# Two transformer blocks with attention mixers, gated FFN and routed experts

A Trainium2 kernel in Tile, and a series of changes to it. Each change is traced through the code, then its result is given.

The kernel takes 256 tokens in two blocks of 128 through two transformer blocks: the first has two attention branches, a convolutional gated FFN and a gated embedding, the second has attention, convolution and pooling branches and 32 routed experts. TensorE multiplies into PSUM banks of tag `b`, many products being formed as three matmuls over high and low halves that `split` or `evac_split` makes. ScalarE and VectorE evacuate the banks and share the elementwise work with GpSimd, while weights stream in by DMA through tags such as `raw`, `w` and `ew`. The second block's mixer is traced as named steps listed in `ORDER`. Tile tracks data dependencies and slot reuse; `manual_schedule(engines={PE})` keeps TensorE in code order, and `after` and `act_set` add order edges without a semaphore.

## The inputs

The reference program's inputs, by name, type and shape:

~~~text
x: float32 [1, 256, 1024]
p: float32 [1, 1, 256, 256]
positions: int32 [1, 256]
w_in: float32 [1, 1024, 1952]
g_pre_mix: float32 [1, 1024]
g_q_lat: float32 [1, 256]
w_q_up: float32 [1, 256, 768]
g_kv_lat: float32 [1, 128]
w_kv_up: float32 [1, 128, 1024]
g_grp_sb: float32 [1, 512]
g_grp_mla: float32 [1, 512]
w_o: float32 [1, 1024, 1024]
g_post_mix: float32 [1, 1024]
g_pre_ffn: float32 [1, 1024]
w_up: float32 [1, 1024, 5632]
conv_w: float32 [1, 3, 5632]
conv_b: float32 [1, 5632]
w_down: float32 [1, 2816, 1024]
g_post_ffn: float32 [1, 1024]
w_ple: float32 [1, 256, 1024]
g_ple_gate: float32 [1, 1024]
w_ple_gate: float32 [1, 1024, 1024]
b_ple_gate: float32 [1, 1024]
g_post_ple: float32 [1, 1024]
c_2: float32 [1, 1024]
mod_w_2: float32 [1, 1024, 6144]
mod_b_2: float32 [1, 6144]
norm1_g_2: float32 [1, 1024]
w_in_2: float32 [1, 1024, 1736]
conv_k_2: float32 [1, 31, 256]
conv_b_2: float32 [1, 256]
conv_ln_g_2: float32 [1, 256]
conv_ln_b_2: float32 [1, 256]
q_norm_g_2: float32 [1, 256]
kv_norm_g_2: float32 [1, 128]
w_uq_2: float32 [1, 256, 8, 64]
w_uk_2: float32 [1, 128, 8, 64]
w_uv_2: float32 [1, 128, 8, 64]
pool_w_2: float32 [1, 4, 64, 64]
pool_scale_2: float32 [1, 256]
w_out_2: float32 [1, 1024, 1024]
norm2_g_2: float32 [1, 1024]
router_g_w_2: float32 [1, 1024, 4]
router_g_b_2: float32 [1, 4]
router_e_w_2: float32 [1, 1024, 4, 8]
router_e_b_2: float32 [1, 4, 8]
exp_w1_2: float32 [1, 32, 1024, 512]
exp_w3_2: float32 [1, 32, 1024, 512]
exp_w2_2: float32 [1, 32, 512, 1024]
final_g_2: float32 [1024]
~~~

## The kernel

This version passes the check below. Parts that the changes do not touch are left out, as marked.

~~~python
import math
from contextlib import ExitStack, nullcontext
import numpy as np
import concourse.bass as bass
import concourse.tile as tile
from concourse import mybir
from concourse._compat import with_exitstack
F32 = mybir.dt.float32
F32R = mybir.dt.float32r
BF16 = mybir.dt.bfloat16
I32 = mybir.dt.int32
AF = mybir.ActivationFunctionType
ALU = mybir.AluOpType
AX = mybir.AxisListType
PSUM = bass.MemoryType.PSUM
PE = mybir.EngineType.PE
P = 128
D = 1024
KC = D // P
SEQ = 256
NB = SEQ // P
FF = 2816
NF = FF // P
EPS = 1e-6
NEG = -1e30
GONE = -3e38
ROPE = 32
N_EXP = 32
HID = 512
CAP = 32
CONV2 = 31
N_A = 5
N_B = 3
N_C = 3
N_TAP = 12
NORM_ACT = {'d0': 1, 'd1': 1}
N_POOL = 0
N_2K = 5
N_1K = 6
N_PR = 6
OUT_G = ()
N_MP = 8
MOE_K = 2
X_AT = {(2, 9): 4, (31, 9): 1, (31, 10): 1}
LAST = 'y01 y12 x2 m02 y24 m24'
ORDER = 'qi0 kT0 qi1 kT1 ix0 ix1 cv0 li0 li1 cv1 ea ea lo0 lo1 ae lw ea ea ea va0 up eh el qk0 qk1 qk2 qk3 va1 d0 sm0 d1 po sm1 w3 e1 e2 c60 c61 w1 dT0 do0 c70 c71 c20 w2 dT1 c30 do1 tp e3 e4 e4 rl g1 c21 c31 c40 w0 ct e1 e1 c50 c51 c41 es es co'
W_AT = (2,)
MIX_ENG = 'VV VV'
SET_LATE = (0, 0)
PLE_LATE = 1
ORDER1 = 'qk2 z1 z0 la0 z2 la1 z3 v0 c0 mb ln0 c3 ln1 mw c1 lt0 p0 c2 p1 lt1 qk1 qr0 mq qr1 p2 qT0 qk3 kv p3 qT1 z6 sc0 z4 sc1 z7 z5 ma c6 c4 v1 c7 c5 gr em p6 F F p4 p7 p5 pT1 pT0 ss o0 o1 xa0 so0 xa1 wo2 wo3 so1 of x40 x50 x60 x70 yf0 x41 x51 fc wg x61 x71 yf1 F F F hF0 F F F hF1'
FM = 4
N_M1 = 8
N_M0 = 8
M_AT = (21,)
ORD = 'G0 g0 r0 G1 n0 g1 r1 F2 t0 k0 F2 q0 n1 t1 k1 q1'
EARLY = {}
RSQ_POOL = 1
INV_FREQ = [float(f) for f in np.float32(1.0) / np.power(np.float32(10000.0), np.arange(0, ROPE, 2, dtype=np.float32)
                                                       / np.float32(ROPE))]
@with_exitstack
def block_pair_kernel(ctx, tc, A, out, dbg=None):
    nc = tc.nc
    V, G, T = nc.vector, nc.gpsimd, nc.tensor
    class Scalar:
        def __init__(self):
            self.latest = []
        def __getattr__(self, name):
            def call(*a, **kw):
                i = getattr(nc.scalar, name)(*a, **kw)
                self.latest = self.latest[-7:] + [i]
                return i
            return call
    S = Scalar()
    ctx.enter_context(tc.manual_schedule(engines={PE}))
    def pool(name, bufs=1, stack=ctx, **kw):
        return stack.enter_context(tc.tile_pool(name=name, bufs=bufs, reuse_waits="tile", **kw))
# ... lines 78 to 91 left out
    NOSYNC = mybir.DependencyInfo(mybir.DependencyClass.NoSync, mybir.DependencyReason.DATA)
    ANY_SET = (AF.Copy, AF.Identity, AF.Square, AF.Relu, AF.Abs)
    tabled = {"set": None, "users": []}
    def act_set(name, late=False):
        ins = nc.scalar.preload_act_table_set(name).ins
        for u in tabled["users"] + ([i.ins for i in S.latest] if late else []):
            tc.add_manual_dep(ins, u.name, NOSYNC, reason="table set")
        tabled["set"], tabled["users"] = ins, []
    def act(dst, src, func, **kw):
        a = S.activation(dst, src, func, **kw)
        if func not in ANY_SET:
            tc.add_manual_dep(a.ins, tabled["set"].name, NOSYNC, reason="table set")
            tabled["users"].append(a.ins)
        return a
    def early(name):
        n = EARLY.get(name, 0)
        return tc.high_priority(offset=n) if n else nullcontext()
    TB = [slice(b * P, (b + 1) * P) for b in range(NB)]
    TBQ = [slice(c * P, (c + 1) * P) for c in range(4)]
    def bank(name):
        return psp.tile([P, 512], F32, tag="b", name=name)
    def tmp(name, cols=D, dt=F32):
        return tp.tile([P, D], dt, tag="t", name=name)[:, :cols]
    def small(name, cols=1, dt=F32):
        return sm.tile([P, cols], dt, tag=f"s{cols}", name=name)
    def load(dst, src):
        return nc.sync.dma_start(dst, src)
    def rows_of(src, n, parts=P, off=0):
        return bass.AP(tensor=src.tensor, offset=src.offset + off, ap=[[0, parts], [1, n]])
    def halves2(t):
        return [t[:, D * i:D * i + D] for i in range(2)]
    def halves(t):
        return [t[:, h] for h in H2]
    def bct(name):
        return bcp.tile([P, D], F32, tag="bc", name=name)
    def row_bc(src, n=D, name="bc"):
        t = bct(name)
        load(t[:, :n], rows_of(src, n))
        return t
    def dump(name, b, t):
        if dbg is not None and name in dbg:
            nc.sync.dma_start(dbg[name][0, TB[b], :], t)
    x = [xp.tile([P, D], F32, name=f"x{b}") for b in range(NB)]
    cols = cp.tile([P, P], F32, name="cols")
    load(cols, A["cols"])
    act_set("silu_and_others")
    def cv(nm, i, ps=slice(0, P)):
        return cols[ps, COL[nm] + i:COL[nm] + i + 1]
    jp = cp.tile([P, P], I32, name="jp")
    G.iota(jp, pattern=[[1, P]], base=0, channel_multiplier=-1)
    ident = cp.tile([P, P], F32, name="ident")
    V.tensor_scalar(ident, jp, 0.0, None, op0=ALU.is_equal)
    nhalf = cp.tile([P, 2], F32, name="nhalf")
    V.memset(nhalf, -0.5)
    eps_t = cp.tile([P, 1], F32, name="eps_t")
    V.memset(eps_t, EPS)
    ones = cp.tile([P, P], F32, name="ones")
    V.memset(ones, 1.0)
    negu = plp.tile([P, P], F32, name="negu")
    V.tensor_scalar(negu, jp, 0.0, -1.0, op0=ALU.is_le, op1=ALU.mult)
    negones = plp.tile([P, P], F32, name="negones")
    V.memset(negones, -1.0)
    mean512 = cp.tile([P, 1], F32, name="mean512")
    V.memset(mean512, 1.0 / 512)
    cbias = plp.tile([P, P], F32, name="cbias")
    V.tensor_scalar(cbias, jp, 0.0, NEG, op0=ALU.is_gt, op1=ALU.mult)
    PW = 16
    winv = cp.tile([P, 2], F32, name="winv")
    for i, wdt in enumerate((2, 4, 8, 16)):
        G.memset(winv[64 * (i % 2):64 * (i % 2) + 64, i // 2:i // 2 + 1], 1.0 / wdt)
    rcp = cp.tile([P, 2, PW], F32, name="rcp")
    G.iota(rcp[:, 0, :], pattern=[[1, PW]], base=1, channel_multiplier=0, allow_small_or_imprecise_dtypes=True)
    V.reciprocal(rcp[:, 0, :], rcp[:, 0, :])
    V.tensor_scalar(rcp[:, 1, :], rcp[:, 0, :], winv[:, 1:2], None, op0=ALU.max)
    V.tensor_scalar(rcp[:, 0, :], rcp[:, 0, :], winv[:, 0:1], None, op0=ALU.max)
    slots = cp.tile([P, CAP], F32, name="slots")
    G.iota(slots, pattern=[[1, CAP]], base=0, channel_multiplier=0, allow_small_or_imprecise_dtypes=True)
    before = cp.tile([P, P], F32, name="before")
    V.tensor_scalar(before, jp, 0.0, None, op0=ALU.is_gt)
    def after(ins, *others):
        for o in others:
            tc.add_manual_dep(ins.ins, o.ins.name, NOSYNC, reason="order")
    EE = G if RSQ_POOL else V
    def rsq(ms, name, cols=1, dst=None, eps=EPS):
        e = small(f"ep_{name}", cols)
        if len(ms) == 2:
            EE.tensor_scalar(e, ms[0], ms[1], eps, op0=ALU.add, op1=ALU.add)
        else:
# ... lines 180 to 183 left out
    def rsq_psum(ms, name, cols=1):
        e, r = small(f"ep_{name}", cols), small(f"rs_{name}", cols)
        act(e, ms, AF.Identity, bias=eps_t)
        G.tensor_tensor(r, e, nhalf[:, :cols], op=ALU.pow)
        return r
    def meansq(src, n, name, first=()):
        ss = small(f"ss_{name}")
        cols = src.shape[-1]
        junk = jkp.tile([P, D], BF16, tag="junk", name=f"junk_{name}")
# ... lines 193 to 197 left out
    def evac_split(dst, src):
        return S.copy(dst[0], src), V.tensor_sub(dst[1], src, dst[0].bitcast(F32))
    def pair_tile(name):
        return (ap_.tile([P, KC, SEQ], F32R, tag="ah", name=name + "_h"),
                ap_.tile([P, KC, SEQ], F32R, tag="al", name=name + "_l"))
    def norm_y(xb, gain, name, add=None, dst=None):
        r = rsq([meansq(xb[:, h], D, f"{name}{i}") for i, h in enumerate(H2)], name)
        y = dst if dst is not None else tmp(f"y_{name}")
# ... lines 206 to 212 left out
        return y
    def to_T(y, dst, b, name):
        for q in range(2):
            pt = bank(f"pt_{name}_{q}")
            for i in range(4):
                T.transpose(pt[:, i * P:(i + 1) * P], y[:, (4 * q + i) * P:(4 * q + i + 1) * P], ident)
            evac_split([d[:, 4 * q:4 * q + 4, TB[b]] for d in dst], pt.rearrange("p (c t) -> p c t", c=4))
    def mm3(o, l, r, start, stop):
        T.matmul(o, l[0], r[0], start=start, stop=False, skip_group_check=True)
        T.matmul(o, l[0], r[1], start=False, stop=False, skip_group_check=True)
        T.matmul(o, l[1], r[0], start=False, stop=stop, skip_group_check=True)
    def split(raw, name, shape, gain=None, eng=V, first=(), home=None, cuts=(0, None)):
        n = math.prod(shape)
        vs = []
        t_ = (home or wsp).tile([P, 2048], F32R, tag="mt" if home else "w", name=f"{name}_w")
        for i in range(2):
            v = t_[:, 1024 * i:1024 * i + n]
            if len(shape) == 2:
                v = v.rearrange("p (a b) -> p a b", a=shape[0])
            elif len(shape) == 3:
                v = v.rearrange("p (a b c) -> p a b c", a=shape[0], b=shape[1])
            vs.append(v)
        if gain is None:
            for c in (slice(*cuts[i:i + 2]) for i in range(len(cuts) - 1)):
                hi = S.copy(vs[0][:, c], raw[:, c])
                lo = eng.tensor_tensor(vs[1][:, c], raw[:, c], vs[0][:, c].bitcast(F32), op=ALU.subtract)
                for i, l in zip((hi, lo), first):
                    after(i, *l)
                    l[:] = [i]
        else:
            act(vs[0], raw, AF.Copy, scale=gain)
            V.scalar_tensor_tensor(vs[1], raw, gain, vs[0].bitcast(F32), op0=ALU.mult, op1=ALU.subtract)
        return vs
    def raw_tile(name):
        return wr.tile([P, 2048], F32, tag="raw", name=name)
    def packed(nm, i, n, off=0):
        a_ = A[nm]
        w_ = a_.shape[-1]
        return bass.AP(tensor=a_.tensor, offset=a_.offset + i * P * w_ + off, ap=[[w_, P], [1, n]])
    def raw_pk(nm, i, shape, name, parts=1):
        n = math.prod(shape)
        t = raw_tile(name)[:, :n]
        m = n // parts
        for j in range(parts):
            load(t[:, j * m:j * m + m], packed(nm, i, m, j * m))
        if len(shape) == 2:
            return t.rearrange("p (a b) -> p a b", a=shape[0])
        return t.rearrange("p (a b c) -> p a b c", a=shape[0], b=shape[1])
    def raw_rows(nm, i, name):
        return raw_pk(nm, i, (2, D), name)
    def tok_split(raw, n, name):
        return [split(raw[:, 4 * q:4 * q + 4, :], f"{name}_{q}", (4, n)) for q in range(2)]
    def tok_block(half, o, hT, b):
        for k in range(KC):
            mm3(o, [t[:, k, TB[b]] for t in hT], [t[:, k % 4, :] for t in half[k // 4]], k == 0, k == KC - 1)
    def tok_unit(raw, n, outs, hT, name):
        half = tok_split(raw, n, name)
        for b in range(NB):
            tok_block(half, outs[b], hT, b)
    def ch_unit(raw, o, hT, name, n=P, w=None, first=(), ks_=(range(KC),)):
        if w:
            for ks in ks_:
                for i, j in ((0, 0), (0, 1), (1, 0)):
                    for k in ks:
                        T.matmul(o, w[i][:, k, :], hT[j][:, k, :], start=(i == j == k == 0),
                                 stop=(i == 1 and k == KC - 1), skip_group_check=True)
            return
        w = split(raw, name, (KC, n), first=first)
        for k in range(KC):
            mm3(o, [t[:, k, :] for t in w], [t[:, k, :] for t in hT], k == 0, k == KC - 1)
    def row_unit(w, l, accs, first, last):
        for n in range(2):
            mm3(accs[n], l, [t[:, H2[n]] for t in w], first, last)
# ... lines 286 to 311 left out
    r1, eps1 = [cp.tile([P, NB], F32, name=nm) for nm in ("r1", "eps1")]
# ... lines 313 to 316 left out
    def w2k(n, name):
        return wk.tile([P, 512], F32, tag="w2k", name=name)[:, :n]
    def w1a(n, name):
        return wk.tile([P, SEQ], F32, tag="w1a", name=name, bufs=6)[:, :n]
    HALF = [slice(0, 64), slice(64, P)]
    qz = [atp.tile([P, 2, SEQ], F32, name=f"qz{par}") for par in range(2)]
    for par in range(2):
        G.memset(qz[par][HALF[1 - par]], 0.0)
    kT = atp.tile([P, 4, SEQ], F32, name="kT")
    vt = [atp.tile([P, 512], F32, name=f"v{b}") for b in range(NB)]
# ... lines 327 to 342 left out
    def qk_proj(u):
        for j in range(2):
            if (u, j) not in pqk:
                qk_mm(u, j)
        qk_ev(u)
# ... lines 348 to 363 left out
    r1_bc = atp.tile([P, SEQ], F32, name="r1_bc")
# ... lines 365 to 370 left out
    pos_i = atp.tile([P, NB], I32, name="pos_i")
    load(pos_i, A["positions"])
    cond = cp.tile([P, KC], F32, name="cond")
    act(cond, cols[:, COL["c_2"]:COL["c_2"] + KC], AF.Silu)
    mrow = [jkp.tile([P, 512], F32, name=f"mrow{r}") for r in range(3)]
    mod_b = A["mod_b_2"]
    def mod_bias():
        for r in range(3):
            load(mrow[r], bass.AP(tensor=mod_b.tensor, offset=mod_b.offset + 2048 * r, ap=[[512, 4], [0, 32], [1, 512]]))
    mbank, mahead, msum = {}, {}, {}
    M_PE = [(1, k) for k in range(N_M1)] + [(0, k) for k in range(N_M0, KC)] + [(2, k) for k in range(KC)]
    M_DVE = [(0, k) for k in range(N_M0)]
    mod_todo, dve_todo, dve_ready = list(M_PE), list(M_DVE), []
    def mod_load(p_, r, k):
        t_ = p_.tile([P, 2048], F32, tag="mt", name=f"r_mod{r}{k}")
        load(t_, packed("mod_w", KC * r + k, 2048))
        return t_
    def F_ahead(p_):
        for rk in mod_todo:
            if rk not in mahead:
                mahead[rk] = mod_load(p_, *rk)
                break
    def F(n=1):
        for r, k in [mod_todo.pop(0) for _ in range(min(n, len(mod_todo)))]:
            first_ = k == (N_M0 if r == 0 else 0)
            if first_:
                mbank[r] = bank(f"mod{r}")
            t_ = mahead.pop((r, k))
            last_ = not mod_todo or mod_todo[0][0] != r
            for g_ in range(4):
                T.matmul(mbank[r][32 * g_:32 * g_ + 32, :], cond[:, k:k + 1].to_broadcast([P, 32]),
                         t_[:, 512 * g_:512 * g_ + 512], start=first_, stop=last_, skip_group_check=True)
            if last_ and r < 2:
                V.tensor_add(mrow[r], mbank[r], mrow[r])
    def mod_ahead(p_):
        if dve_todo:
            r, k = dve_todo.pop(0)
            if r not in msum:
                msum[r] = p_.tile([P, 2048], F32, tag="mt", name=f"msum{r}")
            t_ = mod_load(p_, r, k)
            dve_ready.extend((r, k, t_, h) for h in H4)
    H4 = [slice(0, 1024), slice(1024, 2048)]
    def mod_part(n, *others):
        for r, k, t_, h in [dve_ready.pop(0) for _ in range(min(n, len(dve_ready)))]:
            if k == 0:
                i = V.tensor_scalar(msum[r][:, h], t_[:, h], cond[:, k:k + 1], None, op0=ALU.mult)
            else:
                i = V.scalar_tensor_tensor(msum[r][:, h], t_[:, h], cond[:, k:k + 1], msum[r][:, h], op0=ALU.mult,
                                           op1=ALU.add)
            after(i, *others)
    def mod_sum(r):
        mbank[r] = bank(f"mods{r}")
        for g_ in range(4):
            T.matmul(mbank[r][32 * g_:32 * g_ + 32, :], ones[:, 0:32], msum[r][:, 512 * g_:512 * g_ + 512], start=True,
                     stop=True, skip_group_check=True)
        mod_rows(r)
    def mod_rows(r, *before):
        after(V.tensor_add(mrow[r], mbank[r], mrow[r]), *before)
        if r != 1:
            nm, p0 = (A["norm1_g_2"], 64) if r == 0 else (A["norm2_g_2"], 0)
            nrow = tmp(f"nrow{r}", 512)
            for i in range(2):
                load(nrow[p0 + 32 * i:p0 + 32 * i + 32], rows_of(nm, 512, 32, 512 * i))
            ps_ = slice(p0, p0 + 64)
            V.scalar_tensor_tensor(mrow[r][ps_], mrow[r][ps_], 1.0, nrow[ps_], op0=ALU.add, op1=ALU.mult)
    def mod_bc(t_, r, g0, name):
        for i in range(2):
            g_ = g0 + i
            o = bank(f"mb_{name}{i}")
            T.matmul(o, ones[32 * g_:32 * g_ + 1, :], mrow[r][32 * g_:32 * g_ + 1, :], start=True, stop=True)
            S.copy(t_[i], o)
        return t_
    HR = ROPE // 2
    MAGIC, TWO_PI, C1, C2 = 12582912.0, 2.0 * math.pi, 6.28125, 0.001934051513671875
    C3 = TWO_PI - C1 - C2
    pos_f = atp.tile([P, NB], F32, name="pos_f")
    V.tensor_copy(pos_f, pos_i)
    freq = atp.tile([P, HR], F32, name="freq")
    for i in range(HR):
        G.memset(freq[:, i:i + 1], INV_FREQ[i])
    ang = atp.tile([P, NB, HR], F32, name="ang")
    for b in range(NB):
        V.tensor_scalar(ang[:, b, :], freq, pos_f[:, b:b + 1], None, op0=ALU.mult)
    trig = atp.tile([P, 2, NB, HR], F32, name="trig")
    for i, shift in ((0, math.pi / 2), (1, 0.0)):
        n_ = atp.tile([P, NB, HR], F32, name=f"trn{i}")
# ... lines 457 to 459 left out
        r_ = atp.tile([P, NB, HR], F32, name=f"trr{i}")
# ... lines 461 to 478 left out
    def causal0(t):
        v = t.rearrange("p (a q) -> p a q", q=P)[:, 0:3:2, :]
        G.affine_select(v, v, pattern=[[0, 2], [1, P]], compare_op=ALU.is_gt, fill=0.0, base=0, channel_multiplier=-1)
    zb, spt, aw, ob = {}, {}, {}, {}
    def sb_z(h):
# ... lines 484 to 487 left out
        t_ = wk.tile([P, 384], F32, tag="sbt", name=f"sbt{h}", bufs=5)
# ... lines 489 to 529 left out
    qlT = (atp.tile([P, 2, SEQ], F32R, name="qlT_h"), atp.tile([P, 2, SEQ], F32R, name="qlT_l"))
    kvT = (atp.tile([P, SEQ], F32R, name="kvT_h"), atp.tile([P, SEQ], F32R, name="kvT_l"))
    krT = atp.tile([P, SEQ], F32, name="krT")
    gql = atp.tile([P, 384], F32, name="gql")
    qm = [atp.tile([P, 4, SEQ], F32, name=f"qm{par}") for par in range(2)]
    km = [atp.tile([P, 4, SEQ], F32, name=f"km{par}") for par in range(2)]
    HALF = [slice(0, 64), slice(64, P)]
# ... lines 537 to 560 left out
    vm = [atp.tile([P, 512], F32, name=f"vm{b}") for b in range(NB)]
    mw = {}
    def mla_weights():
        wqv = raw_pk("w_q_up", 0, (2, 768), "r_wqup")
        wqn, wqr = [[t_[:, 1024 * i:1024 * i + 2 * n].rearrange("p (k n) -> p k n", k=2) for i in range(2)]
                    for t_, n in ((wsp.tile([P, 2048], F32R, tag="w", name="wqn"), 512),
                                  (wsp.tile([P, 2048], F32R, tag="w", name="wqr"), 256))]
# ... lines 568 to 578 left out
    def nope_out(dst, o, u):
        o = o.rearrange("p (c t) -> p c t", c=2)
        S.copy(dst[0][HALF[0], 2 * u:2 * u + 2, :], o[HALF[0]])
        V.tensor_copy(dst[1][HALF[1], 2 * u:2 * u + 2, :], o[HALF[1]])
# ... lines 583 to 623 left out
    def heads_of(i):
        par, m = i // 2, i % 2
        return [2 * m + par, 2 * (m + 2) + par]
    slot_of = {h: 2 * i + a for i in range(4) for a, h in enumerate(heads_of(i))}
    def score_at(banks, h, n):
        return banks[slot_of[h] // 2][:, (slot_of[h] % 2) * n:(slot_of[h] % 2 + 1) * n]
# ... lines 630 to 637 left out
    def es_tiles(b, name, tile4):
        return [tile4(f"{name}{i}").rearrange("p (h k) -> p h k", h=8 // (b + 1)) for i in range(b + 1)]
    def softmax(ps_, b, scale, bias, ess, name):
        n = (b + 1) * P
        per = 8 // (b + 1)
        def es(j, k=1):
            return ess[j // per][:, j % per:j % per + k, :]
        mx = small(f"mx_{name}", 8)
# ... lines 646 to 669 left out
    def es_of(ess, j):
        per = 8 // len(ess)
        return ess[j // per][:, j % per, :]
# ... lines 673 to 696 left out
    def mla_scores(b):
        sc = scores(b, lambda par, c: qm[par][:, c], lambda par, c: km[par][:, c], f"m{b}")
        esm[b] = es_tiles(b, f"es{b}", tmp)
        softmax(sc, b, ascale, None, esm[b], f"m{b}")
    ssgs = []
    def ss():
        ssgs.append(bank("ssg"))
        for b in range(NB):
            T.matmul(ssgs[0][:, b:b + 1], sb_sq[0][:, TB[b]], mean512, start=(b == 0), stop=True, skip_group_check=True)
        rg[0] = rsq_psum(ssgs[0][:, 0:2], "g0", 2)
    rg = [None, None]
    PT, sqs, rgm, acca, accb, wo, y_f, mixA = [None] * NB, [None] * NB, [None] * NB, [], {}, {}, {}, []
    def wo_raw(u):
        raw = raw_rows("w_o", u, f"r_wo{u}")
        for j in range(2):
            c = 2 * u + j
            wo[c] = split(raw[:, j, :], f"w_o{c}", (D,), gain=cv("g_grp_mla" if c >= 4 else "g_grp_sb", c % 4))
    def mla_T(b):
        PT[b] = [tmp(f"PT{b}{kb}", 8 * P).rearrange("p (h q) -> p h q", h=8) for kb in range(b + 1)]
        att_T(esm[b], b, PT[b], f"m{b}")
# ... lines 717 to 737 left out
    def mla_ss(b):
        T.matmul(ssgs[0][:, 2 + b:3 + b], sqs[b][:, 0:P], mean512, start=False, stop=True, skip_group_check=True)
        rgm[b] = rsq_psum(ssgs[0][:, 2 + b:3 + b], f"gm{b}")
    gains = []
    def gain_rows():
        gains.extend((row_bc(A["g_post_mix"], name="g_post"), row_bc(A["g_pre_ffn"], name="g_ffn")))
    def residual(xb, fh, gain, name, eng=(V, V)):
        t_ = tmp(f"res_{name}")
        ms = [meansq(f, D, f"{name}{i}") for i, f in enumerate(fh)]
# ... lines 747 to 762 left out
    def ffn_norm(b):
        if not hF:
            hF.extend(pair_tile("hF"))
        y_f[b] = norm_y(x[b], halves(gains[1]), f"nf{b}")
    plT = (plp.tile([P, 2, SEQ], F32R, name="plT_h"), plp.tile([P, 2, SEQ], F32R, name="plT_l"))
    fcols = plp.tile([P, 4, 44], F32, name="fcols")
    def embed():
        pb = w2k(512, "pT").rearrange("p (c t) -> p c t", c=2)
        load(pb, A["pT"])
        evac_split(plT, pb)
    def ffn_cols():
        load(fcols, A["fcols"])
    ft, mp, pools = ExitStack(), ExitStack(), []
    def open_ffn():
        at.close()
        pools.extend((pool("ffn", 2, ft), pool("mp", N_MP, mp, side="right")))
        for _ in range(N_M1 - 2 + KC - N_M0):
            F_ahead(pools[1])
    up_raw, up_w = {}, {}
    def up_weights(c, ahead=False):
        raw = raw_pk("w_up", c, (2, KC, P), f"r_gv{c}")
        up_raw[c] = [raw[:, m] for m in range(2)]
        if ahead:
            up_w[c] = [split(raw[:, m], f"w_{'gv'[m]}{c}", (KC, P)) for m in range(2)]
# ... lines 787 to 805 left out
    def conv3(u, ch, name):
        t_ = fw.tile([P, SEQ], F32, tag="cv", name=f"cv_{name}", bufs=4)
# ... lines 808 to 811 left out
    def ffn_up(c, raw):
        u = bank(f"u{c}")
        u = [u[:, 0:SEQ], bank(f"u{c}v")[:, 0:SEQ] if c == NF - 1 else u[:, SEQ:]]
        w = up_w.get(c) or [None, None]
        for m in range(2):
            ch_unit(raw[m], u[m], hF, f"w_{'gv'[m]}{c}", w=w[m])
        gt = conv3(u[0], c, f"g{c}")
        vl = conv3(u[1], NF + c, f"v{c}")
        act(gt, gt, AF.Gelu_apprx_tanh)
        a_ = fw.tile([P, SEQ], F32, tag="ac", name=f"ac{c}")
        G.tensor_tensor(a_, gt, vl, op=ALU.mult)
        acts[c] = [fw.tile([P, SEQ], F32R, tag=t_, name=f"{t_}{c}", bufs=3) for t_ in ("ach", "acl")]
        act_ins[:] = evac_split(acts[c], a_)
    act_ins = []
    wdn = {}
    def ffn_down(c, b):
        if c not in wdn:
            wdn[c] = split(wds[c], f"w_dn{c}", (D,))
        row_unit(wdn[c], [t[:, TB[b]] for t in acts[c]], down[b], c == 0, c == NF - 1)
    for cp_ in range(NF // 2):
        for c in range(max(1, 2 * cp_), 2 * cp_ + 2):
            up_weights(c)
        rd = raw_rows("w_down", cp_, f"r_d{cp_}")
        while cp_ > 1 and dve_todo and len(dve_ready) < 5:
            mod_ahead(mpp)
        for _ in range((0, 0, 0, 0, 0, 0, 1, 1, 2, 2, 2)[cp_]):
            F_ahead(mpp)
        for j in range(2):
            c = 2 * cp_ + j
            wds[c] = rd[:, j, :]
            ffn_up(c, up_raw[c])
            if c in M_AT:
                mod_sum(M_AT.index(c))
            if c >= 1:
                for b in range(NB):
                    if c < NF - 1 or b == 0:
                        ffn_down(c - 1, b)
                mod_part((c > 4) + (c == 12), act_ins[-1])
# ... lines 850 to 856 left out
    g_pf = row_bc(A["g_post_ffn"], name="g_pf")
    hP = pair_tile("hP")
    rnp = [ep.tile([P, 1], F32, name=f"rnp{b}") for b in range(NB)]
    for b in range(NB):
        residual(x[b], down[b], g_pf, f"f{b}")
        dump("x2", b, x[b])
        rsq([meansq(x[b][:, h], D, f"np{b}{i}") for i, h in enumerate(H2)], f"np{b}", dst=rnp[b])
    raw = raw_rows("w_ple", 0, "r_ple")
    wpl = [split(raw[:, k, :], f"w_ple{k}", (D,), first=[[i] for i in act_ins] if k >= PLE_LATE else ()) for k in range(2)]
    eb = [ep.tile([P, D], F32, name=f"e{b}") for b in range(NB)]
    def ple_e(b):
        for n in range(2):
            o = bank(f"pe{b}{n}")
            for k in range(2):
                mm3(o, [t[:, k, TB[b]] for t in plT], [t[:, H2[n]] for t in wpl[k]], k == 0, k == 1)
            S.copy(eb[b][:, H2[n]], o)
    b_pg = row_bc(A["b_ple_gate"], name="b_pg")
    g_pp = row_bc(A["g_post_ple"], name="g_pp")
    act_set("sigmoid_and_others", SET_LATE[0])
    ple_e(0)
    to_T(x[0], hP, 0, "np0")
    ple_e(1)
    acc = [[bank(f"pg{b}{n}") for n in range(2)] for b in range(NB)]
    wg = {}
    def gate_unit(k, b):
        if k not in wg:
            if k % 2 == 0:
                raw = raw_rows("w_ple_gate", k // 2, f"r_pg{k}")
                wg["raw"] = raw
            wg[k] = split(wg["raw"][:, k % 2, :], f"w_pg{k}", (D,), gain=cv("g_ple_gate", k), home=mpp if k >= 4 else None)
        row_unit(wg[k], [t[:, k, TB[b]] for t in hP], acc[b], k == 0, k == KC - 1)
    hZ = pair_tile("hZ")
    G1, SH1 = halves(bct("G1")), halves(ep.tile([P, D], F32, name="SH1"))
    def ple_gate(b):
        th = halves(tmp(f"pg{b}"))
        for n in range(2):
            V.scalar_tensor_tensor(th[n], acc[b][n], rnp[b], b_pg[:, H2[n]], op0=ALU.mult, op1=ALU.add)
            act(th[n], th[n], AF.Sigmoid)
            V.tensor_mul(th[n], th[n], eb[b][:, H2[n]])
        return th
# ... lines 897 to 948 left out
    def piece_tile(i):
        p_, tag, shape = ring[i % len(ring)]
        t_ = p_.tile(shape, F32, tag=tag, name=f"ew{i}")
        return t_.rearrange("p k n -> p (k n)") if len(shape) == 3 else t_
    def load_piece(i):
# ... lines 954 to 971 left out
        etiles[i] = [t.rearrange(form, **({"m": 2} if kind < 4 else {"j": 4})) for t in ts]
    def grow(p_, n, tag="ew", shape=(P, 2048)):
        for _ in range(n):
            ring.append((p_, tag, list(shape)))
            load_piece(len(ring) - 1)
# ... lines 977 to 981 left out
    es_t = [halves2(esp.tile([P, 2 * D], F32, tag="es", name=f"es2{i}")) for i in range(2)]
    def w1k(name):
        return wk.tile([P, SEQ], F32, tag="w1k", name=name, bufs=N_1K)
    def w2k2(name):
        return wk.tile([P, 2 * SEQ + 32], F32, tag="w2kb", name=name, bufs=N_2K)
    lv, qk_ = [halves2(bp.tile([P, 2 * D], F32, tag=nm, name=nm)) for nm in ("lv", "qk")]
    lnT = lv[0].rearrange("p (c t) -> p c t", c=4)[:, 0:3]
    wi = bp.tile([P, NB, 8], F32, name="wi")
    qiT, k2T = [t.rearrange("p (c t) -> p c t", c=4) for t in qk_]
    kiT = bp.tile([P, SEQ], F32, tag="ki", name="kiT")
    lns = {}
    gq2 = bp.tile([P, 384], F32, tag="gq", name="gq2")
# ... lines 994 to 1018 left out
    def ln_out(b):
        po = bank(f"pln{b}")
        for i in range(3):
            T.transpose(po[:, i * P:(i + 1) * P], lns[b][:, i * P:(i + 1) * P], ident)
        S.copy(lnT[:, :, TB[b]], po[:, 0:384].rearrange("p (c t) -> p c t", c=3))
# ... lines 1024 to 1048 left out
    PAD = CONV2 - 1
    upad = wk.tile([P, 2, PAD + SEQ], F32, name="upad")
    G.memset(upad[:, :, 0:PAD], 0.0)
    ca = wk.tile([P, 2, SEQ], F32, name="ca")
# ... lines 1053 to 1062 left out
    def conv_taps():
        for k in [PAD] + list(range(PAD)):
            src, tap = upad[:, :, k:k + SEQ], [cv("conv_k_2", 2 * k + c) for c in range(2)]
            for c in range(2):
                if k == PAD:
                    V.tensor_scalar(ca[:, c, :], src[:, c], tap[c], cv("conv_b_2", c), op0=ALU.mult, op1=ALU.add)
                elif c == 0 or k < PAD - N_TAP:
                    V.scalar_tensor_tensor(ca[:, c, :], src[:, c], tap[c], ca[:, c, :], op0=ALU.mult, op1=ALU.add)
                elif k == PAD - N_TAP:
                    cb = wk.tile([P, SEQ], F32, name="cb")
                    act(cb, src[:, 1], AF.Copy, scale=tap[1])
                else:
                    pr = wk.tile([P, SEQ], F32, tag="pr", name=f"pr{k}", bufs=N_PR)
# ... lines 1076 to 1081 left out
    TS = slice(PW, PW + SEQ)
    pw = wk.tile([P, 2, 64], F32, name="pw")
    load(pw, A["pool_w"])
    pooled = []
    def up_proj():
        upb = bank("pup")
        raw = raw_pk("w_in2_c", 4, (2, KC, P), "r_up")
        for j in range(2):
            ch_unit(raw[:, j], upb[:, j * SEQ:(j + 1) * SEQ], hZ, f"w_up2{j}")
        pu, s_a, s_b = [w2k2(nm).rearrange("p (c t) -> p c t", c=2) for nm in ("pu", "s_a", "s_b")]
        for t_ in (pu, s_a, s_b):
            G.memset(t_[:, :, 0:PW], 0.0)
        S.copy(pu[:, :, PW:], upb.rearrange("p (c t) -> p c t", c=2))
        def sh(t, c, rs, k):
            return t[rs, c, PW - k:PW + SEQ - k]
        full, top = slice(0, P), slice(64, P)
        G.tensor_tensor(s_a[:, :, TS], pu[:, :, TS], pu[:, :, PW - 1:PW + SEQ - 1], op=ALU.add)
        G.tensor_tensor(s_b[:, 1, TS], sh(s_a, 1, full, 0), sh(s_a, 1, full, 2), op=ALU.add)
        G.tensor_tensor(s_b[top, 0, TS], sh(s_a, 0, top, 0), sh(s_a, 0, top, 2), op=ALU.add)
        G.tensor_copy(s_a[top, 0, TS], s_b[top, 0, TS])
        G.tensor_tensor(s_a[:, 1, TS], sh(s_b, 1, full, 0), sh(s_b, 1, full, 4), op=ALU.add)
        G.tensor_tensor(s_b[top, 1, TS], sh(s_a, 1, top, 0), sh(s_a, 1, top, 8), op=ALU.add)
        G.tensor_copy(s_a[top, 1, TS], s_b[top, 1, TS])
        G.tensor_tensor(s_a[:, :, PW:2 * PW], s_a[:, :, PW:2 * PW], rcp, op=ALU.mult)
        for c in range(2):
            G.tensor_scalar(s_a[:, c, 2 * PW:], s_a[:, c, 2 * PW:], winv[:, c:c + 1], None, op0=ALU.mult)
        G.tensor_tensor(s_a[:, :, TS], s_a[:, :, TS], pu[:, :, TS], op=ALU.subtract)
        pooled.append(s_a)
    def pool_out():
        pb = [bank(f"ppl{i}") for i in range(2)]
        for c in range(2):
            for par in range(2):
                rs = slice(64 * par, 64 * par + 64)
                T.matmul(pb[par][rs, c * SEQ:(c + 1) * SEQ], pw[rs, c, :], pooled[0][rs, c, TS], start=(c == 0),
                         stop=True, skip_group_check=True)
        for c in range(2):
            for par in range(2):
                rs = slice(64 * par, 64 * par + 64)
                src, g_ = pb[par][rs, c * SEQ:(c + 1) * SEQ], cv("pool_scale_2", c, rs)
                hi, lo = [t[rs, 6 + c, :] for t in mix2]
                act(hi, src, AF.Copy, scale=g_)
                V.scalar_tensor_tensor(lo, src, g_, hi.bitcast(F32), op0=ALU.mult, op1=ALU.subtract)
    v2 = halves(lv[1])
    lw, q2 = [], [qiT]
    def lat_load():
        wu = raw_pk("w_lat2", 0, (4, 512), "r_wu")
        lw.extend(wu[:, 2 * i:2 * i + 2] for i in range(2))
    def qk2(c):
        o = bank(f"pq2{c}")
        for k in range(2):
            T.matmul(o[:, :SEQ], lw[0][:, k, c * P:(c + 1) * P], lnT[:, k, :], start=(k == 0), stop=(k == 1))
        T.matmul(o[:, SEQ:], lw[1][:, 0, c * P:(c + 1) * P], lnT[:, 2, :], start=True, stop=True)
        S.copy(q2[0][:, c, :], o[:, :SEQ])
        S.copy(k2T[:, c, :], o[:, SEQ:])
    def val2(b):
        o = bank(f"pv2{b}")
        T.matmul(o, lnT[:, 2, TB[b]], lw[1][:, 1, :], start=True, stop=True)
        S.copy(v2[b], o)
    es2, lg2, pts2 = {}, {}, {}
    def dsa_scores(b):
        lg2[b] = scores(b, lambda par, c: q2[0][HALF[par], c], lambda par, c: k2T[HALF[par], c], f"d{b}")
    def dsa_softmax(b):
        es2[b] = [t.rearrange("p (h k) -> p h k", h=8 // (b + 1)) for t in ([es_t[0][1]], es_t[1])[b]]
        softmax(lg2[b], b, 64.0 ** -0.5, selb[b], es2[b], f"d{b}")
    def dsa_T(b):
        pts2[b] = [t.rearrange("p (h q) -> p h q", h=8) for t in ([es_t[0][0]], es_t[0])[b]]
        att_T(es2[b], b, pts2[b], f"d{b}")
    def dsa_o(b):
        o = att_o(pts2[b], b, v2, f"d{b}")
        evac_split([t[:, 2:6, TB[b]] for t in mix2], o.rearrange("p (c t) -> p c t", c=4))
    mix2, acc, wpo, begun = [], [], {}, set()
    def out_weights(u):
        raw = raw_rows("w_out_2", u, f"r_out{u}")
        for j in range(2):
            wpo[2 * u + j] = split(raw[:, j, :], f"w_out{2 * u + j}", (D,), eng=G if 2 * u + j in OUT_G else V)
    def out_chunk(c, b):
        if not acc:
            acc.extend([bank(f"mo{b_}{n}") for n in range(2)] for b_ in range(NB))
        row_unit(wpo[c], [t[:, c, TB[b]] for t in mix2], acc[b], b not in begun, False)
        begun.add(b)
    mix2.extend(pair_tile("mix2"))
    ewa = pool("ewa", N_A, mt, side="right")
    pcl = []
    def conv_T():
        act_set("silu_and_others")
        for b in range(NB):
            pt = bank(f"pcl{b}")
            for c in range(2):
                T.transpose(pt[:, c * P:(c + 1) * P], ca[:, c, TB[b]], ident)
            pcl.append(pt)
        for b in range(NB):
# ... lines 1173 to 1181 left out
    def conv_out():
# ... lines 1183 to 1187 left out
        for b in range(NB):
            ys_ = w1k(f"ys{b}")
            for c in range(2):
                act(ys_[:, TB[c]], pcb[b][:, TB[c]], AF.Silu, bias=cv("conv_ln_b_2", c), scale=cv("conv_ln_g_2", c))
            evac_split([t[:, 0:2, TB[b]] for t in mix2], ys_.rearrange("p (c t) -> p c t", c=2))
    def mod_bc2(nm, r, g0):
        return mod_bc([w2k2(f"{nm}{i}")[:, :512] for i in range(2)], r, g0, nm)
    def router_load():
        M2["rw"] = bp.tile([P, 384], F32, tag="gq", name="rw")[:, :KC * 36].rearrange("p (k n) -> p k n", k=KC)
        M2["rb"] = m2.tile([P, 36], F32, name="rb")
        load(M2["rw"], A["router_w"])
        load(M2["rb"], rows_of(A["router_b"], 36))
    M2 = {}
    steps = {"lw": lat_load, "up": up_proj, "po": pool_out, "tp": conv_taps, "ct": conv_T,
             "co": conv_out, "rl": router_load, "ea": lambda: grow(ewa, 1),
             "eh": lambda: grow(ap_, 1, "ah", (P, KC, SEQ)), "el": lambda: grow(ap_, 1, "al", (P, KC, SEQ)),
             "ae": lambda: act_set("exp_and_others", SET_LATE[1]),
             "e1": lambda: grow(wr, 1, "raw"), "es": lambda: grow(wsp, 1, "w"),
             "e2": lambda: grow(bp, 1, "qk"), "e3": lambda: grow(bp, 1, "lv"),
             "e4": lambda: grow(esp, 1, "es"), "g1": lambda: M2.update(g1=mod_bc2("g1", 1, 0))}
    for i in range(4):
        steps[f"qk{i}"], steps[f"w{i}"] = (lambda i=i: qk2(i)), (lambda i=i: out_weights(i))
    for i in range(2):
        for nm, f in (("qi", qi_proj), ("kT", ki_T), ("li", ln_in), ("lo", ln_out), ("ix", index_scores), ("cv", conv_proj),
                      ("va", val2), ("d", dsa_scores), ("sm", dsa_softmax), ("dT", dsa_T), ("do", dsa_o)):
            steps[f"{nm}{i}"] = lambda i=i, f=f: f(i)
        for c in range(8):
            steps[f"c{c}{i}"] = lambda i=i, c=c: out_chunk(c, i)
# ... lines 1216 to 1219 left out
    asg, gate, rank, over = [m2.tile([P, NB, N_EXP], F32, name=nm) for nm in ("asg", "gate", "rank", "over")]
    mcol = {}
    for nm, r, g0 in (("SH2", 1, 2), ("G2", 2, 0)):
# ... lines 1223 to 1225 left out
        mcol[nm] = m2.tile([P, 2, 4], F32, name=f"c_{nm}")
# ... lines 1227 to 1233 left out
    def rt_tile(cols, name):
        return m2.tile([P, cols], F32, name=name)
# ... lines 1236 to 1238 left out
    rr = m2.tile([P, NB], F32, name="rr")
# ... lines 1240 to 1255 left out
    def router_rl(b, q):
        for k in range(4 * q, 4 * q + 4):
            T.matmul(lgs[b][:, 0:36], xT4[b][q][:, (k % 4) * P:(k % 4 + 1) * P], rw[:, k, :], start=(k == 0),
                     stop=(k == KC - 1))
# ... lines 1260 to 1317 left out
    g2y = bp.tile([P, 256], F32, tag="ki", name="g2y")
# ... lines 1319 to 1336 left out
    most = m2.tile([P, 1], F32, name="most")
    most_i = m2.tile([P, 1], I32, name="most_i")
# ... lines 1339 to 1346 left out
    def grp(t, c):
        return t.rearrange("p (j c i) -> p c j i", c=4, i=64)[:, c]
    XT = None
    nxt = len(ring)
    ssq = m2.tile([P, NB, 4], F32, name="ssq")
    V.memset(ssq, 0.0)
    def to_moe(gT, yt, js=slice(0, 256), start=False, stop=False):
        for c in range(4):
            rs = slice(32 * c, 32 * c + 32)
# ... lines 1356 to 1359 left out
    def add_x(n):
        for c, b in [xparts.pop(0) for _ in range(n)]:
            T.matmul(moe[c][:, b * 256:(b + 1) * 256], ident, grp(x[b], c), start=False, stop=False,
                     skip_group_check=True)
# ... lines 1364 to 1371 left out
    for e in range(N_EXP):
        i = e % 4
        if i == 0:
            hr = ek.tile([P, NB, 4, CAP], F32, tag="hr", name=f"hr{e}", bufs=1)
# ... lines 1376 to 1379 left out
            XT = ek.tile([P, KC, P], F32, tag="XT", name=f"XT{e}")
# ... lines 1381 to 1398 left out
        gs = ek.tile([P, NB, 4, CAP], F32, tag="gs", name=f"gs{e}", bufs=1)
# ... lines 1400 to 1402 left out
        if e == N_EXP - 3:
            fin = bp.tile([P, 2 * D], F32, tag="lv", name="fin").rearrange("p (b n) -> p b n", b=2)
            fg = bp.tile([P, 2 * D], F32, tag="qk", name="fg")[:, 0:D]
            junk, junk2 = [ek.tile([P, 768], BF16, tag=nm, name=nm, bufs=1) for nm in ("junk", "junk2")]
# ... lines 1407 to 1424 left out
        if e == 2:
            fgr = ek.tile([P, 256], F32, tag="fgr", name="fgr", bufs=1)
# ... lines 1427 to 1430 left out
        gT = ek.tile([P, SEQ], F32, tag="gT", name=f"gT{e}")
        V.tensor_copy(gT, pg[:, :SEQ])
        hm = ek.tile([P, P], F32, tag="hm", name=f"hm{e}")
# ... lines 1434 to 1439 left out
        hmT = ek.tile([P, P], F32, tag="hmT", name=f"hmT{e}")
        V.tensor_copy(hmT, ph[:, 0:P])
        yt = ek.tile([P, 256], F32, tag="ys", name=f"eys{e}")
# ... lines 1443 to 1473 left out
    with tc.If(n_most > CAP):
        wexp = A["exp"].rearrange("(e s) p (k m n) -> e s p k m n", s=6, k=2, m=2)
        ov = [ewa.tile([P, 2048], F32, tag="ew", name=f"ov{i}") for i in range(4)]
# ... lines 1477 to 1485 left out
        wd = ek.tile([P, D], F32, tag="XT", name="ov_wd")
        og = ek.tile([P, NB], F32, tag="og", name="og", bufs=1)
# ... lines 1488 to 1542 left out
_PLAIN = ["x", "g_q_lat", "g_kv_lat", "w_kv_up", "g_post_mix", "g_pre_ffn", "g_post_ffn", "b_ple_gate", "g_post_ple",
          "mod_b_2", "norm1_g_2", "norm2_g_2", "q_norm_g_2", "kv_norm_g_2", "final_g_2"]
def lay_out(inputs):
    I = {k: np.asarray(v) for k, v in inputs.items()}
    o = {k: I[k] for k in _PLAIN}
    def kp(w):
        return w.reshape(-1, P, w.shape[-1]).transpose(1, 0, 2)
    def tok(w, *cuts):
        return np.stack([np.concatenate([kp(w[:, a:a + n]) for a, n in c], 2).reshape(P, -1) for c in cuts])
    def ch(w, *starts):
        return np.stack([np.concatenate([kp(w[:, a:a + P]).reshape(P, -1) for a in st], 1) for st in starts])
    def rows(w):
        return w.reshape(-1, 2, P, w.shape[-1]).transpose(0, 2, 1, 3).reshape(-1, P, 2 * w.shape[-1])
# ... lines 1556 to 1563 left out
    w = I["w_in"][0]
    o["w_in_c"] = ch(w, *((256 * u, 256 * u + P) for u in range(4)))
    o["w_in_t"] = tok(w, *([(a, 256)] for a in (1024, 1280, 1536)))
    o["w_in_l"] = tok(w, [(1792, 160)])
    o["w_q_up"] = rows(I["w_q_up"][0])
    for nm in ("w_o", "w_down", "w_ple", "w_ple_gate", "w_out_2"):
        o[nm] = rows(I[nm][0])
    o["w_up"] = ch(I["w_up"][0], *((P * c, FF + P * c) for c in range(NF)))
    cw = np.concatenate([I["conv_w"][0], I["conv_b"]], 0)
    o["fcols"] = cw.reshape(4, 44, P).transpose(2, 0, 1)
    o["mod_w"] = I["mod_w_2"][0].reshape(KC, P, 3, 2048).transpose(2, 0, 1, 3).reshape(3 * KC, P, 2048)
    w = I["w_in_2"][0]
    o["w_in2_c"] = ch(w, *((a, a + P) for a in (0, 256, 896, 1152, 1480)))
    o["w_in2_q"] = tok(w, [(512, 256)])
    o["w_in2_k"] = tok(w, [(768, 128), (1408, 72)])
    o["pool_w"] = I["pool_w_2"][0].reshape(2, P, 64).transpose(1, 0, 2)
    wq = I["w_uq_2"][0].reshape(2, P, 512).transpose(1, 0, 2).reshape(P, 1024)
# ... lines 1581 to 1584 left out
    ex = np.empty((N_EXP, 6, P, 2, D), np.float32)
    for m, nm in enumerate(("exp_w1_2", "exp_w3_2")):
        ex[:, 0:4, :, :, HID * m:HID * m + HID] = I[nm][0].reshape(N_EXP, 4, 2, P, HID).transpose(0, 1, 3, 2, 4)
    w2 = I["exp_w2_2"][0]
    ex[:, 4:6] = w2.reshape(N_EXP, 2, 2, P, D).transpose(0, 1, 3, 2, 4)
    o["exp"] = ex.reshape(6 * N_EXP, P, 2 * D)
    o["exp_last"] = w2[-1].reshape(2, 2, P, 4, 256).transpose(3, 0, 2, 1, 4).reshape(8, P, 512)
    return o
def kernel(**inputs):
# ... lines 1594 to 1597 left out
    for name, a in lay_out(inputs).items():
        a = np.ascontiguousarray(a)
        arrays[f"in_{name}_dram"] = a
        aps[name] = nc.dram_tensor(f"in_{name}_dram", a.shape, mybir.dt.from_np(a.dtype), kind="ExternalInput").ap()
    out = nc.dram_tensor("out_0_dram", (1, SEQ, D), F32, kind="ExternalOutput").ap()
# ... lines 1603 to 1607 left out
~~~

## The check

Each version is built for the chip and then run in the instruction-level simulator with its race detector on. The run must end, and the outputs must be finite and agree with the reference within bounds. A version can fail by a data race (a PSUM bank conflict among them), a semaphore race, a deadlock, NaN or inf, wrong values, a read of memory that it has not written, or a refusal by the build. The simulator fills memory that was never written with NaN and refuses most reads of bytes that still belong to an earlier tile. Tile gives a tile its slot at its first write; tiles of one tag take their slots in the order in which the code first writes them, while other ready work may be reordered; a deadlock over slots is found when the kernel is built.

## Change 1, to the kernel above

~~~diff
--- before.py
+++ after.py
@@ -43,7 +43,7 @@
 MOE_K = 2
 X_AT = {(2, 9): 4, (31, 9): 1, (31, 10): 1}
 LAST = 'y01 y12 x2 m02 y24 m24'
-ORDER = 'qi0 kT0 qi1 kT1 ix0 ix1 cv0 li0 li1 cv1 ea ea lo0 lo1 ae lw ea ea ea va0 up eh el qk0 qk1 qk2 qk3 va1 d0 sm0 d1 po sm1 w3 e1 e2 c60 c61 w1 dT0 do0 c70 c71 c20 w2 dT1 c30 do1 tp e3 e4 e4 rl g1 c21 c31 c40 w0 ct e1 e1 c50 c51 c41 es es co'
+ORDER = 'qi0 kT0 qi1 kT1 ix0 ix1 cv0 li0 li1 cv1 ea ea lo0 lo1 ae lw ea ea ea va0 up eh el qk0 qk1 pb qk2 qk3 va1 d0 sm0 po d1 sm1 w3 e1 e2 c60 c61 w1 dT0 do0 c70 c71 c20 w2 dT1 c30 do1 tp e3 e4 e4 rl g1 c21 c31 c40 w0 ct e1 e1 c50 c51 c41 es es co'
 W_AT = (2,)
 MIX_ENG = 'VV VV'
 SET_LATE = (0, 0)
@@ -1079,40 +1079,49 @@
                         act(pr, src[:, 1], AF.Copy, scale=tap[1])
                     G.tensor_tensor(cb, cb, pr, op=ALU.add)
         G.tensor_tensor(ca[:, 1, :], ca[:, 1, :], cb, op=ALU.add)
-    TS = slice(PW, PW + SEQ)
     pw = wk.tile([P, 2, 64], F32, name="pw")
     load(pw, A["pool_w"])
-    pooled = []
+    WIN = (2, 4, 8, 16)
+    band, edge = wk.tile([P, 4, P + 16], F32, name="band"), wk.tile([P, 4, 16], F32, name="edge")
+    rt = wk.tile([P, 16], F32, name="rt")
+    G.iota(rt, pattern=[[1, 16]], base=1, channel_multiplier=0, allow_small_or_imprecise_dtypes=True)
+    V.reciprocal(rt, rt)
+    for i, wdt in enumerate(WIN):
+        G.memset(band[:, i], 1.0 / wdt)
+        V.tensor_scalar(edge[:, i], rt, 1.0 / wdt, None, op0=ALU.max)
+    for t_, n in ((band, P + 16), (edge, 16)):
+        G.affine_select(t_, t_, pattern=[[0, 4], [1, n]], compare_op=ALU.is_ge, fill=0.0, base=0, channel_multiplier=-1)
+        for i, wdt in enumerate(WIN):
+            if wdt < n:
+                G.affine_select(t_[:, i], t_[:, i], pattern=[[-1, n]], compare_op=ALU.is_ge, fill=0.0, base=wdt - 1,
+                                channel_multiplier=1)
+        m = min(n, P)
+        V.tensor_sub(t_[:, :, :m], t_[:, :, :m], ident[:, None, :m].to_broadcast([P, 4, m]))
+    puT = wk.tile([P, NB, SEQ], F32, name="puT")
+    pooled = wk.tile([P, 2, SEQ], F32, name="pooled")
     def up_proj():
-        upb = bank("pup")
-        raw = raw_pk("w_in2_c", 4, (2, KC, P), "r_up")
-        for j in range(2):
-            ch_unit(raw[:, j], upb[:, j * SEQ:(j + 1) * SEQ], hZ, f"w_up2{j}")
-        pu, s_a, s_b = [w2k2(nm).rearrange("p (c t) -> p c t", c=2) for nm in ("pu", "s_a", "s_b")]
-        for t_ in (pu, s_a, s_b):
-            G.memset(t_[:, :, 0:PW], 0.0)
-        S.copy(pu[:, :, PW:], upb.rearrange("p (c t) -> p c t", c=2))
-        def sh(t, c, rs, k):
-            return t[rs, c, PW - k:PW + SEQ - k]
-        full, top = slice(0, P), slice(64, P)
-        G.tensor_tensor(s_a[:, :, TS], pu[:, :, TS], pu[:, :, PW - 1:PW + SEQ - 1], op=ALU.add)
-        G.tensor_tensor(s_b[:, 1, TS], sh(s_a, 1, full, 0), sh(s_a, 1, full, 2), op=ALU.add)
-        G.tensor_tensor(s_b[top, 0, TS], sh(s_a, 0, top, 0), sh(s_a, 0, top, 2), op=ALU.add)
-        G.tensor_copy(s_a[top, 0, TS], s_b[top, 0, TS])
-        G.tensor_tensor(s_a[:, 1, TS], sh(s_b, 1, full, 0), sh(s_b, 1, full, 4), op=ALU.add)
-        G.tensor_tensor(s_b[top, 1, TS], sh(s_a, 1, top, 0), sh(s_a, 1, top, 8), op=ALU.add)
-        G.tensor_copy(s_a[top, 1, TS], s_b[top, 1, TS])
-        G.tensor_tensor(s_a[:, :, PW:2 * PW], s_a[:, :, PW:2 * PW], rcp, op=ALU.mult)
+        raw = raw_pk("w_in2_u", 0, (KC, 256), "r_up")
+        o = [bank(f"pup{b}") for b in range(NB)]
+        tok_unit(raw, 256, [t[:, :256] for t in o], hZ, "w_up2")
+        for b in range(NB):
+            S.copy(puT[:, b], o[b][:, :256])
+    def pool_band():
+        pb = bank("pband")
         for c in range(2):
-            G.tensor_scalar(s_a[:, c, 2 * PW:], s_a[:, c, 2 * PW:], winv[:, c:c + 1], None, op0=ALU.mult)
-        G.tensor_tensor(s_a[:, :, TS], s_a[:, :, TS], pu[:, :, TS], op=ALU.subtract)
-        pooled.append(s_a)
+            o = pb[:, c * SEQ:(c + 1) * SEQ]
+            for b, cs_, t_, j in ((0, slice(0, 16), edge, 0), (0, slice(16, P + 16), band, 16), (1, slice(P, SEQ), band, 0)):
+                for par in range(2):
+                    rs = slice(64 * par, 64 * par + 64)
+                    T.matmul(o[rs, cs_], puT[:, b, 128 * c + 64 * par:][:, :64],
+                             t_[:, 2 * c + par, j:j + cs_.stop - cs_.start], start=(c == b == 0 and t_ is edge),
+                             stop=True, skip_group_check=True)
+        S.copy(pooled, pb.rearrange("p (c t) -> p c t", c=2))
     def pool_out():
         pb = [bank(f"ppl{i}") for i in range(2)]
         for c in range(2):
             for par in range(2):
                 rs = slice(64 * par, 64 * par + 64)
-                T.matmul(pb[par][rs, c * SEQ:(c + 1) * SEQ], pw[rs, c, :], pooled[0][rs, c, TS], start=(c == 0),
+                T.matmul(pb[par][rs, c * SEQ:(c + 1) * SEQ], pw[rs, c, :], pooled[rs, c, :], start=(c == 0),
                          stop=True, skip_group_check=True)
         for c in range(2):
             for par in range(2):
@@ -1126,6 +1135,7 @@
     def lat_load():
         wu = raw_pk("w_lat2", 0, (4, 512), "r_wu")
         lw.extend(wu[:, 2 * i:2 * i + 2] for i in range(2))
+    qk_ins = []
     def qk2(c):
         o = bank(f"pq2{c}")
         for k in range(2):
@@ -1198,7 +1208,7 @@
         load(M2["rw"], A["router_w"])
         load(M2["rb"], rows_of(A["router_b"], 36))
     M2 = {}
-    steps = {"lw": lat_load, "up": up_proj, "po": pool_out, "tp": conv_taps, "ct": conv_T,
+    steps = {"lw": lat_load, "up": up_proj, "pb": pool_band, "po": pool_out, "tp": conv_taps, "ct": conv_T,
              "co": conv_out, "rl": router_load, "ea": lambda: grow(ewa, 1),
              "eh": lambda: grow(ap_, 1, "ah", (P, KC, SEQ)), "el": lambda: grow(ap_, 1, "al", (P, KC, SEQ)),
              "ae": lambda: act_set("exp_and_others", SET_LATE[1]),
@@ -1573,7 +1583,8 @@
     o["fcols"] = cw.reshape(4, 44, P).transpose(2, 0, 1)
     o["mod_w"] = I["mod_w_2"][0].reshape(KC, P, 3, 2048).transpose(2, 0, 1, 3).reshape(3 * KC, P, 2048)
     w = I["w_in_2"][0]
-    o["w_in2_c"] = ch(w, *((a, a + P) for a in (0, 256, 896, 1152, 1480)))
+    o["w_in2_c"] = ch(w, *((a, a + P) for a in (0, 256, 896, 1152)))
+    o["w_in2_u"] = tok(w, [(1480, 256)])
     o["w_in2_q"] = tok(w, [(512, 256)])
     o["w_in2_k"] = tok(w, [(768, 128), (1408, 72)])
     o["pool_w"] = I["pool_w_2"][0].reshape(2, P, 64).transpose(1, 0, 2)
~~~

The pool branch's GpSimd window sums are replaced by a token-major projection into `puT` and matmuls with `band` and `edge` in `pool_band`, scheduled as `pb`. Two things are to be checked: whether the `start` flags in `pool_band` make every `pband` column hold exactly its own contributions, columns 128 to 143 included, and whether `band` and `edge` hold each window's weights minus the identity.

`pband` is one bank of 512 columns, 256 per `c`. Each row half receives six matmuls, and `start` is true only for its first, the `edge` one at c = 0. The Trainium skill's page on PSUM states that such a matmul clears the written-bits of the whole bank on the 32-partition quadrants it writes; later matmuls overwrite where a bit is clear and add where it is set. Rows 0–63 and 64–127 lie in different quadrants, and TensorE keeps code order. Within each `c`, columns 0–15, 16–143 and 144–255 are first written by `edge`, block 0 and block 1. Only 128–143 are written twice, and there block 1 adds to block 0.

For row p and column t the two selects keep 0 <= t - p <= wdt - 1. `edge` skips the second cut for 16, where t <= 15 already satisfies it. `band` holds 1/wdt and `edge` max(1/(t+1), 1/wdt), which is 1/min(t+1, wdt). `V.tensor_sub` takes 1 off at t = p; band columns 128–143 have no such p. Offsets 16 and 0 align both blocks.

Verdict: it passes the check.

Result: the version passed the check.

## Change 2, on top of change 1

~~~diff
--- before.py
+++ after.py
@@ -32,7 +32,7 @@
 N_A = 5
 N_B = 3
 N_C = 3
-N_TAP = 12
+N_TAP = 20
 NORM_ACT = {'d0': 1, 'd1': 1}
 N_POOL = 0
 N_2K = 5
@@ -156,14 +156,6 @@
     cbias = plp.tile([P, P], F32, name="cbias")
     V.tensor_scalar(cbias, jp, 0.0, NEG, op0=ALU.is_gt, op1=ALU.mult)
     PW = 16
-    winv = cp.tile([P, 2], F32, name="winv")
-    for i, wdt in enumerate((2, 4, 8, 16)):
-        G.memset(winv[64 * (i % 2):64 * (i % 2) + 64, i // 2:i // 2 + 1], 1.0 / wdt)
-    rcp = cp.tile([P, 2, PW], F32, name="rcp")
-    G.iota(rcp[:, 0, :], pattern=[[1, PW]], base=1, channel_multiplier=0, allow_small_or_imprecise_dtypes=True)
-    V.reciprocal(rcp[:, 0, :], rcp[:, 0, :])
-    V.tensor_scalar(rcp[:, 1, :], rcp[:, 0, :], winv[:, 1:2], None, op0=ALU.max)
-    V.tensor_scalar(rcp[:, 0, :], rcp[:, 0, :], winv[:, 0:1], None, op0=ALU.max)
     slots = cp.tile([P, CAP], F32, name="slots")
     G.iota(slots, pattern=[[1, CAP]], base=0, channel_multiplier=0, allow_small_or_imprecise_dtypes=True)
     before = cp.tile([P, P], F32, name="before")
@@ -1097,8 +1089,7 @@
                                 channel_multiplier=1)
         m = min(n, P)
         V.tensor_sub(t_[:, :, :m], t_[:, :, :m], ident[:, None, :m].to_broadcast([P, 4, m]))
-    puT = wk.tile([P, NB, SEQ], F32, name="puT")
-    pooled = wk.tile([P, 2, SEQ], F32, name="pooled")
+    puT, pooled = [w2k2(nm)[:, :2 * SEQ].rearrange("p (c t) -> p c t", c=2) for nm in ("puT", "pooled")]
     def up_proj():
         raw = raw_pk("w_in2_u", 0, (KC, 256), "r_up")
         o = [bank(f"pup{b}") for b in range(NB)]
@@ -1141,8 +1132,7 @@
         for k in range(2):
             T.matmul(o[:, :SEQ], lw[0][:, k, c * P:(c + 1) * P], lnT[:, k, :], start=(k == 0), stop=(k == 1))
         T.matmul(o[:, SEQ:], lw[1][:, 0, c * P:(c + 1) * P], lnT[:, 2, :], start=True, stop=True)
-        S.copy(q2[0][:, c, :], o[:, :SEQ])
-        S.copy(k2T[:, c, :], o[:, SEQ:])
+        qk_ins[:] = [S.copy(q2[0][:, c, :], o[:, :SEQ]), S.copy(k2T[:, c, :], o[:, SEQ:])]
     def val2(b):
         o = bank(f"pv2{b}")
         T.matmul(o, lnT[:, 2, TB[b]], lw[1][:, 1, :], start=True, stop=True)
~~~

The change raises `N_TAP` to 20, deletes `winv` and `rcp`, takes `puT` and `pooled` from `w2k2`, and records the copies of `qk2` in `qk_ins`. Two things are to be checked: whether `puT`, `pooled` and the later `w2k2` tiles get their slots without a wait cycle, and whether `conv_taps` still adds each tap once with `cb` written before it is read.

Tag `w2kb` has `N_2K` = 5 slots of 544 columns, and `puT` and `pooled` each view 512 of them as 2 by 256. `puT` is first written by `S.copy` in `up_proj` and read by `pool_band`; `pooled` is first written by the last line of `pool_band` and read by `pool_out`. `ORDER` has `up`, `pb`, `po` and later `g1`, whose `mod_bc2` makes two more tiles. These four fit in five slots. A later tile that takes over the slot of `puT` or `pooled` waits on matmuls of `pb` or `po`, which stand earlier in the code and read no later `w2kb` tile, so no circle passes through them.

`PAD` is 30, and k runs 30, then 0 to 29. For c = 1, k = 30 sets `ca`, k = 0–9 add on VectorE, k = 10 writes `cb`, and k = 11–29 pass through `pr` into `cb`: 1 + 10 + 1 + 19 = 31 taps. The write of `cb` precedes all 19 additions, and the closing add reads it after them. Each `pr` slot is freed by its own addition, so six buffers serve all 19.

Verdict: it passes the check.

Result: the version passed the check.

## Change 3, on top of change 2

~~~diff
--- before.py
+++ after.py
@@ -1153,7 +1153,8 @@
     def out_weights(u):
         raw = raw_rows("w_out_2", u, f"r_out{u}")
         for j in range(2):
-            wpo[2 * u + j] = split(raw[:, j, :], f"w_out{2 * u + j}", (D,), eng=G if 2 * u + j in OUT_G else V)
+            wpo[2 * u + j] = split(raw[:, j, :], f"w_out{2 * u + j}", (D,), eng=G if 2 * u + j in OUT_G else V,
+                                   first=[list(qk_ins)])
     def out_chunk(c, b):
         if not acc:
             acc.extend([bank(f"mo{b_}{n}") for n in range(2)] for b_ in range(NB))
~~~

The change passes `list(qk_ins)` as `first` to `split` in `out_weights`, so that output-weight copies are ordered behind recorded copies of `qk2`. Two things are to be checked: whether these edges point only to earlier ScalarE instructions and close no cycle with the `wsp` and `raw` slot waits, and whether the low-half subtraction in `split`, which gets no edge, still waits for its high half.

In `ORDER`, `qk3` precedes `w3`, `w1`, `w2` and `w0`, so `qk_ins` then holds the two `S.copy` instructions of `qk2(3)`. For each of the eight splits `after` adds two NoSync edges from `hi`, also a ScalarE copy, back to them. The two copies wait for bank `pq23`, filled by matmuls that read `lnT` and the tile `r_wu`. That tile takes its `raw` slot at `lw`, before every `r_out` tile, and its printed readers, `qk2` and `val2`, all run before `w3`. The `w` tile of each `hi` is first written later still. No copy of `qk2` thus waits on a slot that an output-weight tile holds, and edge and slot waits run in one direction.

`first` has one entry, so `zip((hi, lo), first)` stops after `hi`. `lo` subtracts `vs[0].bitcast(F32)` from `raw[:, c]`. `vs[0]` is columns 0–1023 of the same tile `t_` that `hi` has just written, so Tile records a read after a write between ScalarE and VectorE and sets the wait. `vs[1]` is columns 1024–2047 and overlaps nothing.

Verdict: it passes the check.

Result: the version passed the check.
